# A change to a kernel

A Trainium2 kernel in Tile. Each change is traced through the code before it is run; then its result is given, and at the end why.

## The inputs

From the reference program:

~~~python
D_MODEL = 1024
BATCH = 1
SEQ = 2048
DEPTH = 1
CHUNK = 64
QBLK = 128
MIX_WIDTH = D_MODEL
DIFF_QK_DIM = 64
DIFF_V_DIM = 2 * DIFF_QK_DIM
DIFF_HEADS = (MIX_WIDTH // 2) // DIFF_V_DIM
SB_DIM = 64
SB_HEADS = (MIX_WIDTH // 2) // SB_DIM
NUM_BUCKETS = 32
MAX_DISTANCE = 128
D_FF = ((8 * D_MODEL + 3 * 256 - 1) // (3 * 256)) * 256
EPS = 1e-6
DIFF_Q_COLS = DIFF_HEADS * 2 * DIFF_QK_DIM
DIFF_V_COLS = DIFF_HEADS * DIFF_V_DIM
SB_COLS = SB_HEADS * SB_DIM
IN_COLS = 2 * DIFF_Q_COLS + DIFF_V_COLS + 3 * SB_COLS
SPLIT_POINTS = (DIFF_Q_COLS, 2 * DIFF_Q_COLS, 2 * DIFF_Q_COLS + DIFF_V_COLS,
                2 * DIFF_Q_COLS + DIFF_V_COLS + SB_COLS,
                2 * DIFF_Q_COLS + DIFF_V_COLS + 2 * SB_COLS)
kernel_name = "hymba_diffattn_stickbreaking_block"
_drawn_inputs = setup_inputs
def setup_inputs(seed: int = 0) -> dict:
    key = jax.random.key(seed)
    ks = jax.random.split(key, 20)
    f32 = jnp.float32
    def gain(k, shape):
        return 1.0 + 0.05 * jax.random.normal(k, shape, f32)
    return {
        "x": jax.random.normal(ks[0], (BATCH, SEQ, D_MODEL), f32),
        "norm1_w": gain(ks[1], (DEPTH, D_MODEL)),
        "w_in": jax.random.normal(ks[2], (DEPTH, D_MODEL, IN_COLS), f32) * D_MODEL ** -0.5,
        "q_norm_w": gain(ks[3], (DEPTH, DIFF_QK_DIM)),
        "k_norm_w": gain(ks[4], (DEPTH, DIFF_QK_DIM)),
        "lambda_q1": 0.1 * jax.random.normal(ks[5], (DEPTH, DIFF_QK_DIM), f32),
        "lambda_k1": 0.1 * jax.random.normal(ks[6], (DEPTH, DIFF_QK_DIM), f32),
        "lambda_q2": 0.1 * jax.random.normal(ks[7], (DEPTH, DIFF_QK_DIM), f32),
        "lambda_k2": 0.1 * jax.random.normal(ks[8], (DEPTH, DIFF_QK_DIM), f32),
        "diff_out_norm_w": gain(ks[9], (DEPTH, DIFF_V_DIM)),
        "sb_out_norm_w": gain(ks[10], (DEPTH, SB_DIM)),
        "w_out": jax.random.normal(ks[11], (DEPTH, MIX_WIDTH, D_MODEL), f32) * MIX_WIDTH ** -0.5,
        "norm2_w": gain(ks[12], (DEPTH, D_MODEL)),
        "w_gate": jax.random.normal(ks[13], (DEPTH, D_MODEL, D_FF), f32) * D_MODEL ** -0.5,
        "w_up": jax.random.normal(ks[14], (DEPTH, D_MODEL, D_FF), f32) * D_MODEL ** -0.5,
        "w_down": jax.random.normal(ks[15], (DEPTH, D_FF, D_MODEL), f32) * D_FF ** -0.5,
        "rel_bias": 0.5 * jax.random.normal(ks[16], (NUM_BUCKETS, DIFF_HEADS), f32),
    }
def setup_inputs(seed=0):
    import zlib
    import numpy as np
    out = dict(_drawn_inputs(seed))
    spreads = {}
    factors = {'lambda_q1': 8.0, 'lambda_k2': 3.289}
    for name, (base, spread) in spreads.items():
        noise = np.random.default_rng([zlib.crc32(name.encode()), seed]).standard_normal(out[name].shape)
        drawn = base * np.exp(spread * noise) if base else spread * noise
        out[name] = __import__('jax').numpy.asarray(drawn.astype(out[name].dtype))
    for name, factor in factors.items():
        out[name] = (out[name] * factor).astype(out[name].dtype)
    return out
~~~

## The kernel

This version passes the check below. Parts that the changes do not touch are left out, as marked.

~~~python
from bisect import insort
from contextlib import ExitStack, contextmanager, nullcontext
import functools
import heapq
import math
import numpy as np
import concourse.bass as bass
import concourse.tile as tile
from concourse import mybir
from concourse.masks import make_identity
F32 = mybir.dt.float32
F16 = mybir.dt.float16
# ... lines 13 to 17 left out
PSUM = bass.MemoryType.PSUM
DRAM = bass.MemoryType.DRAM
S, D, P = 2048, 1024, 128
NT, KT, NC = S // P, D // P, S // 512
FF = 2816
NFG = FF // 256
# ... lines 24 to 32 left out
PRI = {"sc": 400, "spl": 400, "pv": 0, "fin": 0, "pm": -200, "po": 400, "pb": 400, "lw": 0, "fr": 400, "at": 200, "ox": 0, "wm": 0}
# ... lines 34 to 39 left out
QB, KB, ZB, AB, SB, PD = 4, 7, 9, 6, 3, 5
XL = (0, 4, 5, 1, 2, 6, 3)
CU = 3
# ... lines 43 to 56 left out
class Bank:
    def __init__(self, rec, pool, shape, dtype, kw):
        self.rec, self.pool, self.args, self.kw, self.tile = rec, pool, (shape, dtype), kw, None
        tag = kw.get("tag")
        self.slot = (id(pool), tag if tag is not None else kw["name"])
        self.cap = kw.get("bufs", pool.bufs if tag is not None else 1)
        self.psum = pool.psum
        self.shape, self.dtype = tuple(shape), dtype
        size = mybir.dt.size(dtype)
# ... lines 66 to 72 stand in the diff
        return self.tile
    def __getitem__(self, key):
        return View(self, (0, self.shape[0]), self.idx, self.dtype, ())[key]
class View:
    def __init__(self, bank, part, idx, dtype, chain):
        self.bank, self.part, self.idx, self.dtype, self.chain = bank, part, idx, dtype, chain
# ... lines 79 to 83 left out
    def real(self):
        v = self.bank.real()
        for name, args, kw in self.chain:
            v = getattr(v, name)(*args, **kw)
        return v
    def __getitem__(self, key):
        ks = key if isinstance(key, tuple) else (key,)
        if ks == (slice(None),) and not self.chain:
            return self.step(self.part, self.idx, self.dtype, "__getitem__", (key,), {})
        a, b, _ = ks[0].indices(self.part[1] - self.part[0])
        return self.step((self.part[0] + a, self.part[0] + b), self.idx[ks[1:]], self.dtype, "__getitem__", (key,), {})
    def rearrange(self, pattern, **sizes):
        def parse(side):
            out, group = [], None
            for w in side.replace("(", " ( ").replace(")", " ) ").split():
                if w == "(":
                    group = []
                elif w == ")":
                    out.append(group)
                    group = None
                elif group is None:
                    out.append([w])
                else:
                    group.append(w)
            return out
        left, right = (parse(s)[1:] for s in pattern.split("->"))
        dims = dict(sizes)
        for g, n in zip(left, self.idx.shape):
            known = int(np.prod([dims[w] for w in g if w in dims]))
            for w in g:
                if w not in dims:
                    dims[w] = n // known
        names = [w for g in left for w in g]
        v = self.idx.reshape([dims[w] for w in names])
        order = [w for g in right for w in g]
        v = v.transpose([names.index(w) for w in order]).reshape([int(np.prod([dims[w] for w in g])) for g in right])
        return self.step(self.part, v, self.dtype, "rearrange", (pattern,), sizes)
# ... lines 121 to 138 left out
    def rearrange(self, *a, **k):
        return Far(self.home, self.ap.rearrange(*a, **k), self.box)
class Scratch:
    def __init__(self, tile, shape):
        self.tile, self.shape, self.past = tile, shape, []
    def __getitem__(self, key):
        ks = key if isinstance(key, tuple) else (key,)
        box = []
        for d, n in enumerate(self.shape):
            k = ks[d] if d < len(ks) else slice(None)
            box.append(k.indices(n)[:2] if isinstance(k, slice) else (k, k + 1))
        return Far(self, self.tile[key], box)
class Pool:
    def __init__(self, rec, pool, bufs, psum=False):
        self.rec, self.pool, self.bufs, self.psum = rec, pool, bufs, psum
    def tile(self, shape, dtype, **kw):
        if self.rec.on:
            return Bank(self.rec, self, shape, dtype, kw)
        return self.pool.tile(shape, dtype, **kw)
class Op:
    __slots__ = ("n", "eng", "ns", "calls", "deps", "key", "dma", "table", "first", "last", "left", "users", "after", "psum", "out", "at", "fin", "alts", "port")
    @property
    def ins(self):
        return self
    def real(self):
        return self.out.ins
class Engine:
    def __init__(self, rec, real, eng):
        self.rec, self.engine, self.eng = rec, real, eng
    def __getattr__(self, name):
        f = getattr(self.engine, name)
        def call(*args, **kw):
            if self.rec.probe is not None:
                ns, _, table, port = self.rec.price(self.eng, name, args, kw)
                self.rec.probe.append((self.eng, ns, (f, args, kw), table, port))
                return None
            if self.rec.on:
                return self.rec.note(self.eng, name, f, args, kw)
            return f(*map(true, args), **{k: true(v) for k, v in kw.items()})
        return call
def true(v):
    return v.real() if isinstance(v, (Bank, View, Far)) else v
def width(v):
    return int(np.prod(v.shape[1:]))
# ... lines 183 to 188 stand in the diff
            with self.tc.high_priority(k):
                yield
            return
        self.boost += k
        yield
        self.boost -= k
    @contextmanager
    def issue_after(self, op):
        if not self.on:
            with self.tc.issue_after(op.real() if isinstance(op, Op) else op):
                yield
            return
        self.behind.append(op)
        yield
        self.behind.pop()
    def either(self, ways):
# ... lines 205 to 208 left out
        op.alts = [(op.eng, op.ns, op.calls[0], op.table, op.port)] + self.probe
        self.probe = None
        return op
    def price(self, eng, name, args, kw):
        dst = args[0]
        src = args[1] if len(args) > 1 and hasattr(args[1], "shape") else dst
        if eng == "S" or name.startswith("dma"):
            size = int(np.prod(dst.shape)) * mybir.dt.size(dst.dtype)
# ... lines 217 to 219 left out
        n = max(width(dst), width(src))
        if eng == "T":
            if name == "transpose":
                return 118, None, None, False
            r = kw["rhs"]
            return width(r) / 2.4 * (4 if r.dtype == F32 else 1) + 2, None, None, False
        psum = any(isinstance(v, View) and v.bank.psum for v in args)
        if eng == "A":
            f = args[2] if name == "activation" else None
            t = 195 + 0.84 * n + (40 if f is not None else 0) + (190 if kw.get("accum_out") is not None else 0)
            return t, None, {AF.Sigmoid: "s", AF.Exp: "e"}.get(f), False
        if eng == "D":
            if name == "tensor_tensor_scan":
                return 110 + 2.29 * n, None, None, False
            if name == "tensor_tensor_reduce":
                return 300 + 1.04 * n, None, None, False
# ... lines 236 to 248 stand in the diff
            writes.append(reads.pop())
        for k, v in kw.items():
            if isinstance(v, (Bank, View, Far)):
                (writes if k == "accum_out" else reads).append(v)
        ns, dma, table, port = self.price(eng, name, args, kw)
        deps = {o.n for o in self.behind}
        psum = None
        for v in reads:
            self.touch(v, deps, None)
        for v in writes:
            self.touch(v, deps, self.ops)
            if eng == "T":
                psum = v.bank
        g = self.open
        if psum is not None and psum.last is not None:
            deps.add(psum.last.n)
        if g is not None and eng == "T" and g.psum is psum and g.ns + ns <= PIECE and max(deps, default=-1) <= g.n:
            op = g
            deps.discard(g.n)
            op.ns += ns
            op.deps |= deps
            op.calls.append((f, args, kw))
        else:
            op = Op()
            op.n, op.eng, op.ns, op.calls, op.deps, op.key = len(self.ops), eng, ns, [(f, args, kw)], deps, len(self.ops) - self.boost
            op.dma, op.table, op.psum, op.out, op.alts, op.port = dma, table, psum, None, None, port
            self.ops.append(op)
            if eng == "T":
                self.open = op
        if psum is not None:
            psum.last = op
# ... lines 280 to 290 left out
    def touch(self, v, deps, write):
        if isinstance(v, Far):
            for o, box, w in v.home.past:
                if (write is not None or w) and all(a < d and c < b for (a, b), (c, d) in zip(box, v.box)):
                    deps.add(o)
            return
        if not isinstance(v, (Bank, View)):
            return
        b = v if isinstance(v, Bank) else v.bank
        if b.ops:
            deps.add(next(iter(b.ops)))
        h, u = self.where(v)
        own = np.unique(b.owner[h][:, u])
        deps.update(int(o) for o in own if o >= 0)
        if write is not None:
            lo, hi = u.min(), u.max()
            mask = None
            for o, rh, ru, rl, rm in b.readers:
                if rm < lo or rl > hi or rh.stop <= h.start or h.stop <= rh.start or o in deps:
                    continue
                if mask is None:
                    mask = np.zeros(b.owner.shape[1], bool)
                    mask[u] = True
                if mask[ru].any():
                    deps.add(o)
    def mark(self, v, op, write):
        if isinstance(v, Far):
            v.home.past.append((op.n, v.box, write))
            return
        if not isinstance(v, (Bank, View)):
            return
        b = v if isinstance(v, Bank) else v.bank
        b.ops[op.n] = None
        h, u = self.where(v)
        if write:
            b.owner[h, u] = op.n
        else:
            b.readers.append((op.n, h, u, u.min(), u.max()))
# ... lines 329 to 358 stand in the diff
            best = None
            for w in o.alts:
                t = max(now, till[w[0]]) + w[1] * KW[w[0]]
                if w[0] != e:
                    for p in ready[w[0]]:
                        if p.key >= o.key:
                            break
                        if p.alts is None:
                            t += p.ns
                if best is None or t < best[0]:
                    best = (t, w)
            return best[1] if best[1][0] == e else None
        while events:
            now = events[0][0]
            while events and events[0][0] <= now:
                _, _, kind, o = heapq.heappop(events)
                if kind == "ready":
                    for e in {w[0] for w in o.alts} if o.alts else (o.eng,):
                        insort(ready[e], o, key=lambda o: o.key)
                elif kind == "end":
                    for b in o.last:
                        held[b] -= 1
                        if not held[b] and not b.keep:
                            room[b.slot] += 1
                    for u in o.users:
                        u.left -= 1
                        u.after = max(u.after, now + (0 if u.eng == o.eng and not u.alts else LAT[o.eng]))
                        if not u.left:
                            count += 1
                            heapq.heappush(events, (u.after, count, "ready", u))
            for e in ready:
                if till[e] > now:
                    continue
                if e == "D":
                    want = None
                for o in ready[e][:LOOK]:
                    if not can(o):
                        continue
                    w = None
                    if o.alts:
                        w = way(o, e, now)
                        if w is None:
                            continue
                    if w[4] if w else o.port:
                        if shared > now:
                            if e == "D" and want is None:
                                want = o.key
                            continue
                        if e == "P" and want is not None and want < o.key:
                            continue
                    if w:
                        o.eng, o.ns, call, o.table, o.port = w
                        o.calls = [call]
                    break
                else:
                    continue
                for b in o.first:
                    queue[b.slot].remove(b)
                    room[b.slot] -= 1
                for x in {w[0] for w in o.alts} if o.alts else (e,):
                    ready[x].remove(o)
                done.append(o)
                ns = o.ns
                if o.table is not None and o.table != table:
                    table = o.table
                    ns += 1300
                end = till[e] = now + ns
                if o.port:
                    shared = end
                if o.dma is not None:
                    ring = max(ring, now) + o.dma
                    end = max(ring, now + ns + DMA_LAG)
                o.at, o.fin = now, end
# ... lines 432 to 447 stand in the diff
    PE, ACT, DVE, POOL, SP = (Engine(rec, e, c) for e, c in ((nc.tensor, "T"), (nc.scalar, "A"), (nc.vector, "D"), (nc.gpsimd, "P"), (nc.sync, "S")))
    top = ExitStack()
    with top:
        cp = Pool(rec, top.enter_context(tc.tile_pool(name="cp", bufs=1)), 1)
        sm = Pool(rec, top.enter_context(tc.tile_pool(name="sm", bufs=8)), 8)
        dr = top.enter_context(tc.tile_pool(name="dr", bufs=1, space=DRAM))
# ... lines 454 to 465 left out
        def to16(dst, src, n, engines="ADP", psum=False):
            cost = {"A": 0.84 * n + 110, "D": (1.05 if psum else 0.53) * n + 70, "P": 1.1 * n + 80}
            if rec.on:
                ways = {"A": lambda: ACT.copy(dst, src), "D": lambda: DVE.tensor_copy(dst, src), "P": lambda: POOL.tensor_scalar(dst, src, 1.0, 0.0, op0=ALU.mult, op1=ALU.add)}
                return rec.either([ways[e] for e in engines])
            e = pick(**{k: cost[k] for k in engines})
            if e == "A":
                ACT.copy(dst, src)
            elif e == "D":
                DVE.tensor_copy(dst, src)
            else:
                POOL.tensor_scalar(dst, src, 1.0, 0.0, op0=ALU.mult, op1=ALU.add)
        def tt(dst, a_, b_, op, n, engines="DP"):
            cost = {"D": 1.15 * n + 70, "P": 2.45 * n + 80}
            if rec.on:
                ways = {"D": lambda: DVE.tensor_tensor(dst, a_, b_, op), "P": lambda: POOL.tensor_tensor(dst, a_, b_, op)}
                return rec.either([ways[e] for e in engines])
            e = pick(**{k: cost[k] for k in engines})
            (DVE if e == "D" else POOL).tensor_tensor(dst, a_, b_, op)
        def pri(k):
            def deco(f):
                @functools.wraps(f)
                def g(*args):
                    with rec.high_priority(PRI[k]) if PRI[k] else nullcontext():
                        return f(*args)
                return g
            return deco
        def nm(s):
            uid[0] += 1
            return f"{s}{uid[0]}"
        def c1(n=1, name="c"):
            t = cp.tile([P, n], F32, name=nm(name))
# ... lines 498 to 503 stand in the diff
        def times(o, a_, b_, c=None):
            DVE.tensor_scalar(o[:], a_[:], b_[:], c, op0=ALU.mult, **({} if c is None else {"op1": ALU.mult}))
        def pow2(m, r, p):
            DVE.tensor_scalar(m, m, 1.0e-18, None, op0=ALU.max)
            DVE.tensor_scalar(r.bitcast(I32), m.bitcast(I32), EXPM, EXPM, op0=ALU.bitwise_and, op1=ALU.bitwise_xor)
# ... lines 509 to 513 left out
        def absmax(dst, src):
            DVE.tensor_reduce(dst, src, op=ALU.max, axis=AX.X, apply_absolute_value=True)
        def rstd(dst, ss, mul, eps):
            n = dst.shape[-1]
            if n > 1:
                ACT.activation(dst, ss, AF.Identity, bias=eps, scale=mul)
            else:
                DVE.tensor_scalar(dst, ss, mul, eps, op0=ALU.mult, op1=ALU.add)
            POOL.tensor_tensor(dst, dst, mhalf[:, :n], ALU.pow)
        def norm_gain(src, w):
            if src is not None:
                SP.dma_start(w, src.partition_broadcast(P))
# ... lines 526 to 531 left out
        xs = Scratch(dr.tile([NT, P, 2 * D], F16, name="xs"), [NT, P, 2 * D])
        hd = Scratch(dr.tile([NT, P, D], F32, name="hd"), [NT, P, D])
        split = Scratch(dr.tile([NFG, 3, P, 7 * 2 * 512], F16, name="split"), [NFG, 3, P, 7 * 2 * 512])
        xcd = [Scratch(dr.tile([7, P, 4, D], F16, name=f"xcd{h}"), [7, P, 4, D]) for h in range(2)]
        ms = Scratch(dr.tile([NT, P, KT, 256], F16, name="ms"), [NT, P, KT, 256])
# ... lines 537 to 540 left out
        def across(dst, pt, cols, where=None):
# ... lines 542 to 570 left out
        def split_weight(hi, lo, st, n, sW, engines="P"):
# ... lines 572 to 583 left out
        def norm_tile(xf, xn, wgt, junk=None):
# ... lines 585 to 589 left out
        def x_ops(xn, xt, half, j, bufs, engines="ADP", tte="DP"):
# ... lines 591 to 611 left out
        pp = Pool(rec, pjs.enter_context(tc.tile_pool(name="pp", bufs=2, side="right")), 2)
        with ExitStack() as ph1:
# ... lines 614 to 616 left out
            s16p = Pool(rec, ph1.enter_context(tc.tile_pool(name="s16p", bufs=1)), 1)
# ... lines 618 to 645 left out
            r_1, p_1, _ = norm_gain(None, w1[:, :D])
            @pri("lw")
            def load_w(g, st=None):
                first = st is not None
# ... lines 650 to 682 left out
            def proj_tile(G, xt):
# ... lines 684 to 686 left out
                for kt in range(KT):
                    for xi, wi in ((0, 0), (0, 1), (1, 0)):
                        last = PE.matmul(pj[:, :384], lhsT=xv[:, xi, kt, :], rhs=G["w"][:, wi, kt, :], start=n == 0, stop=n == 23)
# ... lines 690 to 694 left out
            def proj_turned(G, xt, pq, pv, r):
                xv = xt[:].rearrange("p (s k n) -> p s k n", s=2, k=KT)
                for c in range(3):
                    n = 0
                    for kt in range(KT):
                        for xi, wi in ((0, 0), (0, 1), (1, 0)):
                            w_, x_ = G["w"][:, wi, kt, 128 * c : 128 * c + 128], xv[:, xi, kt, :]
                            o = pv[:, P * r : P * r + P] if c == 2 else pq[:, 256 * c + P * r : 256 * c + P * r + P]
                            last = PE.matmul(o, lhsT=x_ if c == 2 else w_, rhs=w_ if c == 2 else x_, start=n == 0, stop=n == 23)
# ... lines 704 to 744 left out
            def split_psum(hi, lo, src, n, sc=2.0 ** -11):
                if rec.on:
                    rec.either([lambda: ACT.mul(hi, src, sc), lambda: DVE.tensor_scalar(hi, src, sc, None, op0=ALU.mult)])
                elif pick(A=0.84 * n + 60, D=1.05 * n + 70) == "A":
# ... lines 749 to 754 left out
            def proj_out(g, G, pj, B, t):
                st, v, raw = B
                j = t % 4
                if g < 4:
                    split_psum(v[:, j, :P], v[:, j, P:], pj[:, 256:384], 128)
                    if rec.on:
                        rec.either([lambda: ACT.mul(raw[:, j, :], pj[:, :256], 2.0 ** -11), lambda: DVE.tensor_scalar(raw[:, j, :], pj[:, :256], 2.0 ** -11, None, op0=ALU.mult)])
                    elif pick(A=270, D=335) == "A":
# ... lines 763 to 773 left out
            def proj_batch(g, G, B):
                st, v, raw = B
                qT, kT = new_qk()
                if g < 4:
                    rq = raw[:].rearrange("p t (c e) -> p t c e", e=64)
                    sq = st[:].rearrange("p c t s e -> p (c t s e)")[:, :2048].bitcast(F32)
                    ACT.activation(sq.rearrange("p (t c e) -> p t c e", t=4, c=4), rq, AF.Square)
                    note("A", 950)
                    ss = sm.tile([P, 16], F32, tag="ss", bufs=2, name=nm("ss"))
                    DVE.tensor_reduce(ss[:], sq.rearrange("p (c e) -> p c e", e=64), op=ALU.add, axis=AX.X)
# ... lines 784 to 790 stand in the diff
                    for o in range(2):
                        src = rq[:, :, 2 * o : 2 * o + 2, :]
                        d = st[:, 2 * o : 2 * o + 2].rearrange("p c t s e -> p t c s e")
                        to16(d[:, :, :, 0, :], src, 512)
                        tt(d[:, :, :, 1, :], src, d[:, :, :, 0, :], ALU.subtract, 512)
                for T, c in ((qT[:, 2:4], 0), (kT[:], 2)):
                    SP.dma_start_transpose(T.rearrange("p c t n -> p (c t) n"), st[:, c : c + 2].rearrange("p c t s e -> p (c t s e)"))
                for o in (0, 64):
                    SP.dma_start(qT[o : o + 64, 0:2].rearrange("p c t n -> p (c t n)"), qT[64 - o : 128 - o, 2:4].rearrange("p c t n -> p (c t n)"))
                G["q"].append(qT)
                G["k"].append(kT)
            def proj(g, G, fresh=None, t0=0):
                for t in range(t0, NT):
                    if fresh is not None:
                        feed(t)
                        xt = ahead.pop(0)
                    else:
                        xt = pp.tile([P, 2 * D], F16, tag="xt", bufs=3, name=nm("xt"))
                        SP.dma_start(xt[:], xs[t])
                    if t % 4 == 0:
                        v = sp.tile([P, 4, 256], F16, tag="v", bufs=KB, name=nm("v"))
                        G["v"].append(v)
                    if g >= 4 and t % 8 == 0:
                        G["r"].append(bias[:].rearrange("p h n -> p (h n)") if (g, t) in ((5, 0), (6, 8)) else pp.tile([P, 4, 256], F32, tag="raw", name=nm("vr"))[:].rearrange("p t n -> p (t n)"))
                    if turned(g):
                        if t % 4 == 0:
                            qT, kT = new_qk()
                            G["q"].append(qT)
                            G["k"].append(kT)
                        if t % 2 == 0:
                            pq, pv_ = (psj.tile([P, 512], F32, tag="pj", name=nm("pj")) for _ in range(2))
# ... lines 822 to 826 left out
                        if t == NT - 1:
# ... lines 828 to 831 left out
                        st = pp.tile([P, 4, 4, 2, 64], F16, tag="st", name=nm("st"))
# ... lines 833 to 851 left out
                    aT = pp.tile([P, 4, 4, 2, 64], F16, tag="st", name=nm("aT"))[:].rearrange("p c t s e -> p (c t) (s e)")
# ... lines 853 to 894 left out
            def score_chunk(G, sc, i, q, m, w):
                terms = ((2 + m, m), (m, m))
                for o, (a_, b_) in enumerate(terms):
                    last = PE.matmul(sc[:, : 128 * w].rearrange("p (t n) -> p t n", n=P), lhsT=G["q"][i // 4][:, a_, i % 4, :], rhs=G["k"][q][:, b_, 0:w, :], start=o == 0, stop=o == len(terms) - 1)
# ... lines 899 to 907 left out
            def diff_attn(g, G):
# ... lines 909 to 960 left out
                def values(i, aTs, ssum):
                    r, k = fq(g, i)
                    if r == 0:
                        ypd[0] = ps.tile([P, 512], F32, tag="yp", name=nm("yp"))
                    yp = ypd[0]
                    for q, (b, n, aT) in enumerate(aTs):
                        pv(G, yp, P * r, aT, b, n, 0, 128, r == 0 and q == 0, r == k - 1 and q == len(aTs) - 1)
                    if r == k - 1:
                        finish(g, G, i, k, yp, ssum)
                held = []
# ... lines 971 to 981 left out
            def sb_attn(g, G):
                last = {}
# ... lines 984 to 986 left out
                def stage_a(i, m, b):
# ... lines 988 to 990 left out
                    carry = 0.0 if b == i // 8 else last[m][:, 0:1]
# ... lines 992 to 998 left out
                    for c in range((n - 1) // 512, -1, -1):
# ... lines 1000 to 1014 left out
                        carry = om[:, lo : lo + 1]
# ... lines 1016 to 1021 left out
                                aT = pp.tile([P, 4, 4, 2, 64], F16, tag="st", name=nm("aT"))[:].rearrange("p c t s e -> p (c t) (s e)")
# ... lines 1023 to 1058 left out
                done = 0
# ... lines 1060 to 1078 left out
            def fresh(t):
                if t < 3:
                    xf, xn = xpre[t], z4()
                else:
                    xf, xn = z4(), z4()
# ... lines 1084 to 1187 left out
            def load_wo(n):
# ... lines 1189 to 1196 left out
                else:
                    hi, lo = (z4()[:, :1024].bitcast(F16) for _ in range(2))
                sts = [z4(), z4()]
                for q, st in enumerate(sts):
                    SP.dma_start(st[:, :D].rearrange("p (k n) -> p k n", k=4), a["w_out"][0, 512 * q : 512 * q + 512, 256 * n : 256 * n + 256].rearrange("(k p) n -> p k n", p=P))
                rW, pW, ko = c1(), c1(), c1()
                sW = weight_scale([st[:, :D] for st in sts], rW[:], pW[:], psj.tile([P, 512], F32, tag="pj", name=nm("osc")), hi[:, :D].bitcast(mybir.dt.bfloat16))
                for q, st in enumerate(sts):
# ... lines 1205 to 1207 left out
                for z in (hi, lo):
                    z.bank.keep = True
                wos.append([z.rearrange("p (k n) -> p k n", k=KT) for z in (hi, lo)])
                kos.append(ko)
            w2 = bias[:].rearrange("p h n -> p (h n)")
            def out_proj():
                for t in range(NT):
                    mt = pp.tile([P, 2 * D], F16, tag="xt", bufs=3, name=nm("mt"))[:].rearrange("p (k n) -> p k n", k=KT)
                    with rec.high_priority(PRI["wm"]) if PRI["wm"] else nullcontext():
                        mts.append(SP.dma_start(mt, ms[t]))
                    if t in spare:
                        xf = spare[t].bitcast(F32)
                    else:
                        xf = pp.tile([P, 4, 4, 2, 64], F16, tag="st", name=nm("xf"))[:].rearrange("p c t s e -> p (c t s e)").bitcast(F32)
                    SP.dma_start(xf, x[t * P : (t + 1) * P, :])
                    for h in range(2):
                        po = psj.tile([P, 512], F32, tag="pj", name=nm("po"))
                        for n in range(2):
                            q = 0
                            sl = slice(256 * n, 256 * n + 256)
                            for kt in range(KT):
                                for xi, wi in ((0, 0), (0, 1), (1, 0)):
                                    PE.matmul(po[:, sl], lhsT=mt[:, kt, P * xi : P * xi + P], rhs=wos[2 * h + n][wi][:, kt, :], start=q == 0, stop=q == 23)
                                    q += 1
# ... lines 1232 to 1244 stand in the diff
                    held[:] = [z4(), z4()]
                xn = held[t % 2]
                norm_tile(xf, xn[:, :D], w2)
                for h in range(2):
                    ACT.copy(xn[:, 512 * h : 512 * h + 512], transposed(xn, 512 * h)[:])
                note("D", 1150)
                note("A", 1000)
                if t % 2 == 1:
                    for _ in x_ops([z[:, :D].rearrange("p (d n) -> p d n", d=2) for z in held], z4()[:, :D].rearrange("p (d n) -> p d n", d=2), t // 8, t % 8 // 2, lambda: s16p.tile([P, 2048], F16, tag="s16", bufs=SB, name=nm("x16"))[:]):
                        pass
            op = out_proj()
            outs = 0
            advance(NT - LAG0)
            for g in range(NG):
                advance(NT * g + (5 if g >= 4 else 4))
                for fr, i in (diff_attn if g < 4 else sb_attn)(g, Gs[g]):
                    advance(max(NT * g + min(4 * (i // 4 + 1) + (g >= 4), NT), int(NT * (g + 1 + fr) - (LAG * (1 - LF * fr * (g == NG - 1)) if g else LAG0 + (LAG - LAG0) * fr))))
# ... lines 1262 to 1280 stand in the diff
                if pst_n[0] % 4:
                    return ps2.tile([P, 512], F32, tag="b", bufs=6, name=nm(t))
                return psj.tile([P, 512], F32, tag="pj", name=nm(t))
            r_2, p_2, r_24 = rp2
            scales = {}
# ... lines 1286 to 1299 stand in the diff
            unsaved = []
            def store(n):
                while len(unsaved) > n:
# ... lines 1303 to 1312 stand in the diff
                for _ in load_ffn(*args):
                    pass
            def load_ffn(half, fg, names, W):
                eng = "ADP" if fg == 0 else WE
                sc = scales.setdefault(fg, {})
                for nme in names:
                    if half == 1:
# ... lines 1320 to 1322 left out
                        late = nme == "d" and fg == NFG - 1
                        w16 = (fd if nme == "d" and not late else fw).tile([P, 7, 2, 512], F16, tag="wd" if nme == "d" and not late else "wgu", bufs=2, name=nm("w" + nme))
                        SP.dma_start(w16[:].rearrange("p o s n -> p (o s n)"), split[fg, "gud".index(nme)])
                        W[nme] = w16
                        continue
                    st = stage(fg, nme)
                    yield
                    r, p, sW = c1(), c1(), c1()
                    sq = fw.tile([P, 2048], BF16, tag="sq", bufs=1, name=nm("sq"))
                    if nme == "d":
# ... lines 1333 to 1337 left out
                    w16 = (fd if nme == "d" else fw).tile([P, 7, 2, 512], F16, tag="wd" if nme == "d" else "wgu", bufs=2, name=nm("w" + nme))
                    pt = pst("fsc")
                    def columns(m):
                        with behind():
                            for k in range(KT):
                                PE.matmul(pt[:, :256], lhsT=ones[:], rhs=sq[:, 256 * k : 256 * k + 256], start=k == 0, stop=k == KT - 1)
                        DVE.tensor_reduce(m, pt[:, :256], op=ALU.max, axis=AX.X)
                    scale_end((lambda m: across(m, pt, cols, behind())) if nme == "d" else columns, r[:], p[:], True, sW)
                    sc[nme] = (r, p, sW)
                    sW = sc[nme][2]
                    tte = "DP" if fg == 0 else "P"
                    sx = fw.tile([P, 512], F32, tag="sx", bufs=1, name=nm("sx"))
# ... lines 1350 to 1405 left out
            def quad(wv, X, tag, bufs, c11, hooks):
                def at(n):
                    hooks(n)
                def cst():
                    return fp.tile([P, 512], F32, tag=tag, bufs=bufs, name=nm(tag))
# ... lines 1411 to 1492 left out
            def down(half, units, hs, last, hook=None):
# ... lines 1494 to 1499 left out
                def ust():
                    return fp.tile([P, 512], F32, tag="cu", bufs=CU, name=nm("cu"))
                def acc(dst, po, src):
                    DVE.scalar_tensor_tensor(dst, po[:], kd[:], src, op0=ALU.mult, op1=ALU.add)
                def first(j):
# ... lines 1505 to 1508 left out
                for j in range(4):
# ... lines 1510 to 1539 left out
                    tt(c21, c21, u3[:], ALU.add, 512, ae)
                    tt(c22, c22, u3[:], ALU.add, 512, ae)
                    for q in range(2):
                        t = 8 * half + 2 * j + q
                        SP.dma_start(out[t * P : (t + 1) * P, :] if last else hd[t], hs[j][q][:])
            def build_x():
                w2f, xa, xb, xt = (hp.tile([P, D], F32, tag="hs", bufs=4, name=nm("bx")) for _ in range(4))
                SP.dma_start(w2f[:], a["norm2_w"].partition_broadcast(P))
                DVE.tensor_scalar(w2f[:], w2f[:], r_24[:], None, op0=ALU.mult)
                b16 = fd.tile([P, 7, 2, 512], F16, tag="wd", bufs=2, name=nm("b16"))[:].rearrange("p o s n -> p (o s n)")
# ... lines 1550 to 1554 left out
                for j in (2, 3):
                    for q, z in enumerate((xa, xb)):
                        rows.append(SP.dma_start(z[:], hd[8 + 2 * j + q]))
# ... lines 1558 to 1564 left out
                            with behind():
                                for k in range(4):
                                    PE.transpose(tr[:, P * k : P * k + P], z[:, 512 * h + P * k : 512 * h + P * k + P], id32[:])
                            ACT.copy(z[:, 512 * h : 512 * h + 512], tr[:])
                        note("A", 1000)
                    yield
# ... lines 1571 to 1596 stand in the diff
                    next(ticks, None)
            tick(1)
            load_now(0, 0, "d", W)
            steps = [(h, f) for h in range(2) for f in range(NFG)]
            units = []
            hs = None
            chains = {}
            late_at = ((5, 9, 10, 11, 12, 13, 14), (3, 7, 8, 9, 10, 11, 12))
            for i, (half, fg) in enumerate(steps):
                if i == NFG:
                    load_x(1, XL)
                due = (len(units) == 2 and i + 1 < len(steps)) or (fg == 0 and units)
# ... lines 1609 to 1613 left out
                def go(key, n=1):
                    for _ in range(n):
                        next(chains.get(key, iter(())), None)
                def start(key, *args):
                    chains[key] = load_ffn(*args)
                    go(key)
# ... lines 1620 to 1622 left out
                def in_gate(s):
# ... lines 1624 to 1626 left out
                    elif s < 5:
                        go("u")
                    elif s == 5:
                        go("u", 9)
                        if more and i > 0:
                            start("d", half, fg, "d", W)
# ... lines 1633 to 1635 left out
                def in_up(s):
                    if s < 3:
                        go("g")
                    elif s == 3:
# ... lines 1640 to 1643 left out
                    elif s < 6:
                        go("d")
                    elif s == 6:
# ... lines 1647 to 1650 left out
                sg = gate(W, X, in_gate)
                if not more:
                    load_now(half, fg, "d", W)
                if due:
                    down(dh, units, hs, dh != half, lambda: go("g"))
                    units = []
                act = up(W, X, sg, in_up, not more)
                if more and steps[i + 1][0] == 1:
                    go("u", 9)
                units.append((W, act))
# ... lines 1661 to 1666 stand in the diff
    import concourse.bacc as bacc
    from concourse.bass_utils import run_bass_kernel_spmd
    nc = bacc.Bacc("TRN2", target_bir_lowering=False, num_devices=1)
    arrays, aps = {}, {}
    for name in _INS:
# ... lines 1672 to 1682 left out
~~~

## The check

Each version is built for the chip and then run in the instruction-level simulator with its race detector on. The run must end, and the outputs must be finite and agree with the reference within bounds. A version can fail by a data race, a semaphore race, a deadlock, NaN or inf, wrong values, a read of memory that it has not written, or a refusal by the build. The simulator fills memory that was never written with NaN and refuses most reads of bytes that still belong to an earlier tile. Tile gives a tile its slot at its first write; tiles of one tag take their slots in the order in which the code first writes them, while other ready work may be reordered; a deadlock over slots is found when the kernel is built.

## Change 1, to the kernel above

~~~diff
--- before.py
+++ after.py
@@ -66,7 +66,7 @@
         n = int(np.prod(shape[1:]))
         self.idx = (np.arange(n, dtype=np.int32) * size).reshape(shape[1:])
         self.owner = np.full((2, n * size // 2), -1, np.int32)
-        self.readers, self.ops, self.last, self.keep = [], {}, None, False
+        self.readers, self.ops, self.last, self.keep, self.carry = [], {}, None, False, False
     def real(self):
         if self.tile is None:
             self.tile = self.pool.pool.tile(*self.args, **self.kw)
@@ -183,6 +183,7 @@
 class Recorder:
     def __init__(self, tc):
         self.tc, self.on, self.ops, self.boost, self.behind, self.open, self.probe = tc, False, [], 0, [], None, None
+        self.base, self.room, self.till, self.ring, self.table, self.shared = 0, {}, dict.fromkeys("TADPS", 0.0), 0.0, None, 0.0
     @contextmanager
     def high_priority(self, k):
         if not self.on:
@@ -236,13 +237,13 @@
             if name == "memset":
                 return 100 + 0.5 * n, None, None, n > 16
             if n <= 16:
-                return 200, None, None, False
+                return 220, None, None, False
             if name in ("tensor_copy", "tensor_scalar"):
                 return (290 if kw.get("accum_out") is not None else 150) + (1.05 if psum else 0.55) * n, None, None, not psum
             return 180 + 1.07 * n, None, None, not psum and name != "tensor_reduce"
         if n <= 16:
             return (420 + 165 * n if name == "tensor_tensor" else 400), None, None, False
-        return (min(190 + 1.91 * n, 430 + 1.45 * n) if name == "tensor_tensor" else 165 + 0.9 * n), None, None, True
+        return (190 + 1.91 * n if name == "tensor_tensor" else 165 + 0.9 * n), None, None, True
     def note(self, eng, name, f, args, kw):
         writes, reads = [args[0]], [v for v in args[1:] if isinstance(v, (Bank, View, Far))]
         if name == "tensor_tensor_reduce":
@@ -329,30 +330,41 @@
         if b not in self.banks:
             self.banks[b] = None
     def start(self):
-        self.on, self.ops, self.banks = True, [], {}
+        self.on, self.base, self.banks, self.open = True, len(self.ops), {}, None
     def order(self):
-        ops = self.ops
-        for o in ops:
+        ops, base = self.ops, self.base
+        new = ops[base:]
+        for o in new:
             o.deps.discard(o.n)
-            o.users, o.left, o.first, o.last, o.after = [], len(o.deps), [], [], 0.0
-        for o in ops:
+            o.users, o.first, o.last, o.after = [], [], [], 0.0
+            o.left = sum(d >= base for d in o.deps)
+        for o in new:
             for d in o.deps:
-                ops[d].users.append(o)
-        queue, room, held = {}, {}, {}
+                if d >= base:
+                    ops[d].users.append(o)
+                else:
+                    o.after = max(o.after, ops[d].fin)
+        queue, room, held = {}, self.room, {}
         for b in sorted(self.banks, key=lambda b: next(iter(b.ops))):
-            b.first = ops[next(iter(b.ops))]
-            b.first.first.append(b)
-            queue.setdefault(b.slot, []).append(b)
-            room[b.slot] = b.cap
-            held[b] = len(b.ops)
-            for o in b.ops:
+            n = next(iter(b.ops))
+            own = [o for o in b.ops if o >= base]
+            if n >= base:
+                ops[n].first.append(b)
+                queue.setdefault(b.slot, []).append(b)
+                room.setdefault(b.slot, b.cap)
+            elif not b.carry:
+                continue
+            held[b] = len(own) + (n >= base and b.carry)
+            for o in own:
                 ops[o].last.append(b)
-        events = [(0.0, n, "ready", o) for n, o in enumerate(ops) if not o.left]
+        events = [(o.after, n, "ready", o) for n, o in enumerate(new) if not o.left]
         heapq.heapify(events)
-        count = len(ops)
+        count = len(new)
         ready = {e: [] for e in "TADPS"}
-        till = dict.fromkeys(ready, 0.0)
-        ring, table, done, shared, want = 0.0, None, [], 0.0, None
+        till, ring, table, shared, want, done = self.till, self.ring, self.table, self.shared, None, []
+        for e, t in till.items():
+            count += 1
+            heapq.heappush(events, (t, count, "idle", e))
         def can(o):
             return all(b in queue[b.slot][: room[b.slot]] for b in o.first)
         def way(o, e, now):
@@ -432,16 +444,15 @@
                 count += 2
                 heapq.heappush(events, (now + ns, count - 1, "idle", e))
                 heapq.heappush(events, (end, count, "end", o))
-        assert len(done) == len(ops), (len(done), len(ops), [(e, [(o.n, o.calls[0][0].__name__) for o in r[:3]]) for e, r in ready.items()])
-        self.span = now
+        assert len(done) == len(new), (len(done), len(new), [(e, [(o.n, o.calls[0][0].__name__) for o in r[:3]]) for e, r in ready.items()])
+        self.ring, self.table, self.shared, self.span = ring, table, shared, now
         return done
     def issue(self):
         done = self.order()
         self.on = False
-        with self.tc.manual_schedule():
-            for o in done:
-                for f, args, kw in o.calls:
-                    o.out = f(*map(true, args), **{k: true(v) for k, v in kw.items()})
+        for o in done:
+            for f, args, kw in o.calls:
+                o.out = f(*map(true, args), **{k: true(v) for k, v in kw.items()})
 def block(tc, a, out):
     nc = tc.nc
     rec = Recorder(tc)
@@ -498,6 +509,7 @@
             return t
         id32 = cp.tile([P, P], F32, name="id32")
         make_identity(nc, id32[:])
+        top.enter_context(tc.manual_schedule())
         rec.start()
         mhalf = c1(16, "mh")
         DVE.memset(mhalf[:], -0.5)
@@ -784,7 +796,7 @@
                     rs = sm.tile([P, 16], F32, tag="rs", bufs=2, name=nm("rs"))
                     rstd(rs[:], ss[:], 2.0 ** -16 / 64, G["epsk"][:])
                     rsb = rs[:].rearrange("p (t c) -> p t c", c=4).unsqueeze(3).to_broadcast([P, 4, 4, 64])
-                    DVE.tensor_tensor(rq, rq, rsb, ALU.mult)
+                    tt(rq, rq, rsb, ALU.mult, 1024)
                     note("D", 2300)
                     gb = gk[:].unsqueeze(1).unsqueeze(1).to_broadcast([P, 4, 2, 64])
                     tt(rq[:, :, 2:4, :], rq[:, :, 2:4, :], gb, ALU.mult, 512)
@@ -1232,13 +1244,14 @@
                             xl = xf[:, 512 * h + 256 * n : 512 * h + 256 * n + 256]
                             DVE.scalar_tensor_tensor(xl, po[:, sl], kos[2 * h + n][:], xl, op0=ALU.mult, op1=ALU.add)
                     note("D", 1400)
-                    SP.dma_start(hd[t], xf)
                     if t >= 12:
+                        late.append((hd[t], xf))
                         yield
                         continue
+                    SP.dma_start(hd[t], xf)
                     post(t, xf)
                     yield
-            held = []
+            held, late = [], []
             @pri("ox")
             def post(t, xf):
                 if t % 2 == 0:
@@ -1262,19 +1275,20 @@
                     while g == NG - 1 and len(wos) == 4 and outs < Gs[g].get("fin", 0) and (outs + 2) * (outs + 3) / 272 < fr - LO:
                         next(op)
                         outs += 1
-            while outs < 12:
+            while outs < NT:
                 next(op)
                 outs += 1
             rec.issue()
         with ExitStack() as ph2:
-            ps2 = ph2.enter_context(tc.tile_pool(name="ps2", bufs=2, space=PSUM, reuse_waits="tile"))
-            fw = ph2.enter_context(tc.tile_pool(name="fw", bufs=2, reuse_waits="tile"))
+            rec.start()
+            ps2 = Pool(rec, ph2.enter_context(tc.tile_pool(name="ps2", bufs=2, space=PSUM, reuse_waits="tile")), 2, True)
+            fw = Pool(rec, ph2.enter_context(tc.tile_pool(name="fw", bufs=2, reuse_waits="tile")), 2)
             xops = {}
             def open_x(os):
                 for o in os:
-                    xops[o] = ph2.enter_context(tc.tile_pool(name=f"xp{o}", bufs=1, reuse_waits="tile"))
+                    xops[o] = Pool(rec, ph2.enter_context(tc.tile_pool(name=f"xp{o}", bufs=1, reuse_waits="tile")), 1)
             open_x(XL[:6])
-            fd = ph2.enter_context(tc.tile_pool(name="fd", bufs=2, reuse_waits="tile"))
+            fd = Pool(rec, ph2.enter_context(tc.tile_pool(name="fd", bufs=2, reuse_waits="tile")), 2)
             pst_n = [0]
             def pst(t):
                 pst_n[0] += 1
@@ -1286,14 +1300,14 @@
             rows = []
             front = [None]
             def behind():
-                return tc.issue_after(front[0]) if front[0] is not None else nullcontext()
+                return rec.issue_after(front[0]) if front[0] is not None else nullcontext()
             stages = fw.tile([P, 2, 2048], F32, name="stages", bufs=1)
             turn = [0]
             def stage(fg, nme):
                 st = stages[:, turn[0]]
                 turn[0] ^= 1
                 f0 = 256 * fg
-                with tc.issue_after(rows[1].ins) if (fg, nme) == (1, "u") else nullcontext():
+                with rec.issue_after(rows[1].ins) if (fg, nme) == (1, "u") else nullcontext():
                     fetch(st, f0, nme)
                 store(0)
                 return st
@@ -1303,10 +1317,11 @@
                     dst, w16 = unsaved.pop(0)
                     SP.dma_start(dst, w16[:].rearrange("p o s n -> p (o s n)"))
             def fetch(st, f0, nme):
+                q = ACT if f0 == 0 and nme != "d" else SP
                 if nme == "d":
                     SP.dma_start(st.rearrange("p (f n) -> p f n", f=2), a["w_down"][0, f0 : f0 + 256, :].rearrange("(f p) n -> p f n", p=P))
                 else:
-                    SP.dma_start(st.rearrange("p (k n) -> p k n", k=KT), a["w_gate" if nme == "g" else "w_up"][0, :, f0 : f0 + 256].rearrange("(k p) n -> p k n", p=P))
+                    q.dma_start(st.rearrange("p (k n) -> p k n", k=KT), a["w_gate" if nme == "g" else "w_up"][0, :, f0 : f0 + 256].rearrange("(k p) n -> p k n", p=P))
             ones = fw.tile([P, P], BF16, name="ones", bufs=1)
             DVE.memset(ones[:], 1.0)
             def load_now(*args):
@@ -1571,26 +1586,27 @@
                     yield from x_ops([d2(z) for z in (xa, xb)], d2(xt), 1, j, bufs, "AP", "DP")
             W = {}
             X = [None] * 7
-            def load_x(half, os):
+            def load_x(half, os, q=SP):
                 for o in os:
                     X[o] = xops[o].tile([P, 4, 2, 4, P], F16, tag=f"X{o}", name=nm("X"))
-                    SP.dma_start(X[o][:].rearrange("p t s k n -> p (t s k n)"), xcd[half][o].rearrange("p t n -> p (t n)"))
+                    q.dma_start(X[o][:].rearrange("p t s k n -> p (t s k n)"), xcd[half][o].rearrange("p t n -> p (t n)"))
             level()
             load_now(0, 0, "g", W)
-            load_x(0, XL[:3])
-            next(op)
-            next(op)
+            load_x(0, XL[:3], ACT)
             load_now(0, 0, "u", W)
-            load_x(0, XL[3:6])
-            next(op)
-            next(op)
-            for _ in op:
-                pass
+            load_x(0, XL[3:6], ACT)
+            for dst, xf in late:
+                SP.dma_start(dst, xf)
+            for b in X + list(W.values()):
+                if isinstance(b, Bank):
+                    b.carry = True
+            rec.issue()
             pjs.close()
+            rec.start()
             open_x(XL[6:])
             load_x(0, XL[6:])
-            fp = ph2.enter_context(tc.tile_pool(name="fp", bufs=2, reuse_waits="tile"))
-            hp = ph2.enter_context(tc.tile_pool(name="hp", bufs=1, reuse_waits="tile"))
+            fp = Pool(rec, ph2.enter_context(tc.tile_pool(name="fp", bufs=2, reuse_waits="tile")), 2)
+            hp = Pool(rec, ph2.enter_context(tc.tile_pool(name="hp", bufs=1, reuse_waits="tile")), 1)
             ticks = build_x()
             def tick(n):
                 for _ in range(n):
@@ -1661,6 +1677,7 @@
                 if not more:
                     down(half, units, [load_hs(half, 0, True)], True)
                 W = Wn
+            rec.issue()
 _INS = ["x", "norm1_w", "w_in", "q_norm_w", "k_norm_w", "lambda_q1", "lambda_k1", "lambda_q2", "lambda_k2",
         "diff_out_norm_w", "sb_out_norm_w", "w_out", "norm2_w", "w_gate", "w_up", "w_down", "rel_bias"]
 def kernel(**inputs):
~~~

### Trace

1. Hunks in order.
 - `Bank` gains `carry`. `Recorder` gains `base, room, till, ring, table, shared`, which persist.
 - `price`: two cost numbers.
 - `start`/`order`/`issue`: several recorded segments over one `ops` list. Slot room and clocks survive between them, and `manual_schedule` leaves `issue`.
 - `manual_schedule` is entered on `top`, after the identity.
 - `proj_batch`: the `rq * rsb` product goes through `tt`, on D or P, [P,4,4,64].
 - `out_proj`: stores `hd[12..15]` wait in `late`. All 16 tiles run in segment 1.
 - Phase 2: `ps2, fw, xp*, fd, fp, hp` become recorder pools. `behind` and `stage` use `rec.issue_after`.
 - `fetch`, `load_x`: some loads are issued from ACT.
 - Segment 2 ends before `pjs.close()`. X and W banks get `carry`. Segment 3 ends with a new `rec.issue()`.

2. Numbering. `start` sets `base = len(self.ops)`: 0 at first, then N1, then N1+N2. New ops take `op.n = len(self.ops)`, so `ops[d]` stays valid. `o.left = sum(d >= base ...)` counts only new dependencies. An older one gives `o.after = max(o.after, ops[d].fin)`, and `o.fin` was set when that op was ordered. An op with only old dependencies has left 0 and enters `events` as ready. No op is counted twice or waits for an "end" that never comes.

3. Could an engine never wake in segment 2? `self.till` may exceed the first event time, and `if till[e] > now: continue` skips that engine. The loop `for e, t in till.items()` pushes an "idle" event at exactly that time. Heap keys stay distinct, since ready events use 0..len(new)-1 and these start above. The wake-up exists.

4. Could an open TensorE group be extended after issue? `start` sets `self.open` to None, so `g is not None` fails for the first matmul of a segment. A bank's `psum.last.n` is still a legal old dependency.

5. Slots that cross from segment 2 to 3. Tag "wgu" has cap 2, and segment 2 writes the g and u tiles. With `carry`, `held[b] = len(own) + 1`, which stops at 1, so room stays 0. In segment 3 `n < base` and `carry` gives `held[b] = len(own)`, so the slot returns after the last segment 3 access. A third "wgu" tile waits for that. X: `XL[:6]` is 0,4,5,1,2,6, and `X[3]` is None when the loop runs, so `isinstance(b, Bank)` skips it. `load_x(0, XL[6:])` makes it in segment 3. The second half's X tiles queue behind these.

6. Untagged banks: `stages` and `ones` are used in both segments without `carry`. Their slot is `(id(pool), name)`, and no other tile has that name. Their release in segment 2 gives room that nobody takes. In segment 3 the `elif not b.carry: continue` comes before `o.last` is filled, so `held[b]` is not looked up. `c1` tiles have unique names from `nm`, so the same holds. "sq" and "sx" tiles serve one load each, and both segment 2 loads run to the end through `load_now`.

7. Who writes the moved data? Segment 1 writes `xf` through `scalar_tensor_tensor`, and segment 2 reads it in `SP.dma_start(dst, xf)`. `touch` puts the writer in the dependencies, and Tile orders the real pair. `build_x` reads `hd[8 + 2 * j + q]` for j=2,3, which is rows 12 to 15, in segment 3 after the late stores. `Scratch.past` supplies that dependency. DMA queue order is not relied on, which matters since the Trainium skill's DMA page says two DMAs are ordered only by a completion wait.

8. Does the delayed read break slot turnover? `xf` is either `spare[t].bitcast(F32)` or a `pp` tile with tag "st", whose pool has bufs=2. No `carry` or `keep` is set on an "st" tile, so the recorder releases it after its last segment 1 access. With "st" for all of t=12..15, the write of t=14's `xf` would be emitted while tiles 12 and 13 still await stores emitted in segment 2. Under a fixed order that closes a cycle over slots. An `aT` tile after two late `xf` tiles with tag "st" would do the same.

9. Which branch runs for 12 to 15 is decided by the lines that fill `spare`, and they are left out. In the old code t=12..15 ran after `ph1` had closed, so a spare for them likely lives outside `ph1`. The four-tile cycle is therefore conditional: present if `spare` misses these rows, absent if it holds four buffers without later tenants. This remains the largest open point.

10. Do the weights of `out_proj` last? `wos` banks have `keep = True`, so the recorder never frees them. All 16 rows now finish before `rec.issue()`. For t<12 the `s16p` and `z4` tiles are used inside `ph1`, as before. `pjs.close()` follows the issue of segment 2, whose late stores and "pj" tiles are emitted by then.

11. PSUM: `pst` uses `ps2` tag "b" with bufs=6 plus `psj` "pj". The bank counts do not change. "pj" room continues through `room.setdefault`, and segment 1 returned its banks, so `room` starts at the right number.

12. New operands. `tt(rq, rq, rsb, ...)` has SBUF inputs only: `rq` comes from `raw` in `pp`, and `rsb` from `rs` in `sm`. Pool is allowed there: no operand is in PSUM, which it cannot access, and the next `tt` on `rq` with `gb` already offers Pool the same kind of product. The operation is elementwise in place on identical addresses, and only one of the two alternatives is issued. Its results agree to fp32.

13. ACT loads: `q.dma_start` from ACT is plain, without cast. The Trainium skill's DMA page allows plain DMAs from SP and ACT. `price` takes the `name.startswith("dma")` branch, so the ring model covers them. Weight `d` keeps SP.

14. `rec.issue_after(rows[1].ins)`: `rows` now holds Ops, and `Op.ins` returns the Op itself, so `self.behind` yields `o.n`. It is used for (1,"u"), in segment 3. `build_x` is recorded there too, and the old code needed `rows[1]` at the same place in the program. `front[0]` is set in lines left out.

15. Could the recorder's own assertion fire in segment 3? Queues follow first-op order and keys follow code order, and no tile's release needs a later tile of its tag in the printed code. `hs` has four buffers, and `build_x` takes four at its start, as before. No cycle is seen there.

16. Weighing. The carried room, old dependencies, clocks and PSUM groups close. The riskiest new access is the late read of `xf`. Its data order is closed by the dependency that `touch` adds, but its slot depends on `spare`. The delay looks workable only with separate buffers for rows 12 to 15, and the printed lines do not exclude them. A pass is forecast narrowly; a failure would most likely be a slot deadlock at build.

Verdict before the run: it passes the check (chance of passing: 56 in 100).

### Result

The version passed the check.

## Why change 1 passed

A near version deadlocked:

~~~text
DeadlockException: Deadlock detected!
Tile X3612_22721 (needed by I-22722, InstDMACopy from kernel.py::453) is waiting for a slot of tag 'X0' of pool 'xp0' (bufs=1); all of that tag's slots are held by X2895_21947.
Tile wd3010_22928 (needed by I-22929, InstTensorScalarPtr from kernel.py::453) is waiting for a slot of tag 'wd' of pool 'fd' (bufs=2); all of that tag's slots are held by b162914_22307, wd2920_22223.
If the tiles on a line above must be live at the same time, raise bufs= for their tag or give some of them another tag.
  line 1691, in kernel: with tile.TileContext(nc, schedule_with_timeline_sim=True) as tc:
~~~

From that version to this one:

~~~diff
--- before.py
+++ after.py
@@ -67,5 +67,5 @@
         self.idx = (np.arange(n, dtype=np.int32) * size).reshape(shape[1:])
         self.owner = np.full((2, n * size // 2), -1, np.int32)
-        self.readers, self.ops, self.last, self.keep = [], {}, None, False
+        self.readers, self.ops, self.last, self.keep, self.carry = [], {}, None, False, False
     def real(self):
         if self.tile is None:
@@ -348,11 +348,13 @@
         for b in sorted(self.banks, key=lambda b: next(iter(b.ops))):
             n = next(iter(b.ops))
-            if n < base:
+            own = [o for o in b.ops if o >= base]
+            if n >= base:
+                ops[n].first.append(b)
+                queue.setdefault(b.slot, []).append(b)
+                room.setdefault(b.slot, b.cap)
+            elif not b.carry:
                 continue
-            ops[n].first.append(b)
-            queue.setdefault(b.slot, []).append(b)
-            room.setdefault(b.slot, b.cap)
-            held[b] = len(b.ops)
-            for o in b.ops:
+            held[b] = len(own) + (n >= base and b.carry)
+            for o in own:
                 ops[o].last.append(b)
         events = [(o.after, n, "ready", o) for n, o in enumerate(new) if not o.left]
@@ -1596,4 +1598,7 @@
             for dst, xf in late:
                 SP.dma_start(dst, xf)
+            for b in X + list(W.values()):
+                if isinstance(b, Bank):
+                    b.carry = True
             rec.issue()
             pjs.close()
~~~

The easiest place to break was a tile written in one recorded segment and still read in the next. Six of the first half's seven X tiles (one slot per tag) and the first "wgu" pair are loaded in segment 2 and read in segment 3. `held[b] = len(own) + (n >= base and b.carry)` leaves a count of one after segment 2, so `room[b.slot]` stays taken. In segment 3 the same line counts only `own`, and the slot returns after the last read there.

The near version had `if n < base: continue` and `held[b] = len(b.ops)`. At segment 2 that count covers only the accesses recorded so far, so the slot counted as free afterwards. The recorder could then order the second half's X0 load before the first half's reads. Its message fits: X3612 waits for the only X0 slot, held by X2895. X3612's instruction I-22722 was also emitted before I-22929, which first writes wd3010, although the name counter puts wd3010 earlier in the code.

The "wd" line is likely a consequence, since its tiles are first written in segment 3. The deciding rule comes from the code (recorder bookkeeping) and the stated slot rule: what is emitted must fit the real slots.

On a chip. No chip run of this version is shown, and a pass in the simulator leaves that open.

The trace in hindsight. The forecast was right. Step 5 decided it: it ran `held[b]` through both segments and found room kept at 0 until the last segment 3 access, which is exactly what the near version lacked. Steps 8 and 9 left open a slot cycle over the late `xf` tiles, resting on the left-out lines that fill `spare`; the pass settles that no such cycle arises in this version, without showing which buffers are used. Step 16 ranked that doubt above the carried slots, where the near version in fact broke. The part of step 5 about W rests on a left-out assignment for the first half, and the home of `raw` in step 12 on left-out lines.

To carry over. When a recorder that models pool slots is split into segments, check that a tile written in one segment and read in the next keeps its slot counted as taken until its last read in the later segment.
